# Reordering the gate/up stage of the feed-forward phases on the scalar and vector engines

A Trainium2 kernel in raw Bass, reviewed for correctness before it was run.

## The reference

~~~python
import math
import jax, jax.numpy as jnp
from jax import lax
import numpy as np
D_MODEL = 1024
BATCH = 1
SEQ = 256
DEPTH = 1
D_MIX = D_MODEL
ATT_WIDTH = D_MIX // 2
POOL_WIDTH = D_MIX - ATT_WIDTH
HEAD_DIM = 64
N_HEADS = ATT_WIDTH // HEAD_DIM
IDX_HEADS = 4
IDX_DIM = 64
IDX_ROPE_DIM = 32
INDEX_TOPK = 256
POOL_WINDOWS = (2, 4, 8, 16)
N_POOL_GROUPS = len(POOL_WINDOWS)
POOL_CH = POOL_WIDTH // N_POOL_GROUPS
D_FF = 2816
ROPE_THETA = 10000.0
NORM_EPS = 1e-6
Q_BLOCK = 128
IN_SPLITS = (ATT_WIDTH, ATT_WIDTH, ATT_WIDTH, IDX_HEADS * IDX_DIM, IDX_DIM, IDX_HEADS, POOL_WIDTH)
IN_COLS = sum(IN_SPLITS)
def rms_norm(x, g):
    xf = x.astype(jnp.float32)
    y = xf * lax.rsqrt(jnp.mean(xf * xf, axis=-1, keepdims=True) + NORM_EPS)
    return (y * g.astype(jnp.float32)).astype(x.dtype)
def rope(x, pos, rot_dim):
    half = rot_dim // 2
    inv = ROPE_THETA ** (-jnp.arange(half, dtype=jnp.float32) / half)
    ang = pos.astype(jnp.float32)[:, None] * inv[None, :]
    cos = jnp.cos(ang)[:, None, :]
    sin = jnp.sin(ang)[:, None, :]
    xr = x[..., :rot_dim].astype(jnp.float32)
    x1, x2 = xr[..., :half], xr[..., half:]
    rot = jnp.concatenate([x1 * cos - x2 * sin, x2 * cos + x1 * sin], axis=-1).astype(x.dtype)
    return jnp.concatenate([rot, x[..., rot_dim:]], axis=-1)
def swiglu(x, w_gate, w_up, w_down):
    return (jax.nn.silu(x @ w_gate) * (x @ w_up)) @ w_down
def dsa_attention(q, k, v, q_idx, k_idx, w_idx, top_k):
    B, S, H, Dh = q.shape
    nb = S // Q_BLOCK
    key_pos = jnp.arange(S)
    scale = Dh ** -0.5
    def to_blocks(a):
        return a.reshape((B, nb, Q_BLOCK) + a.shape[2:]).swapaxes(0, 1)
    def block(args):
        qb, qib, wb, posb = args
        rel = jax.nn.relu(jnp.einsum('bthd,bsd->bths', qib, k_idx).astype(jnp.float32))
        score = jnp.einsum('bth,bths->bts', wb.astype(jnp.float32), rel)
        causal = key_pos[None, :] <= posb[:, None]
        score = jnp.where(causal[None], score, -jnp.inf)
        _, idx = lax.top_k(score, top_k)
        valid = idx <= posb[None, :, None]
        k_sel = jax.vmap(lambda kk, ii: kk[ii])(k, idx)
        v_sel = jax.vmap(lambda vv, ii: vv[ii])(v, idx)
        logits = jnp.einsum('bthd,btkhd->bhtk', qb, k_sel).astype(jnp.float32) * scale
        logits = jnp.where(valid[:, None], logits, -jnp.inf)
        p = jax.nn.softmax(logits, axis=-1).astype(v.dtype)
        return jnp.einsum('bhtk,btkhd->bthd', p, v_sel)
    pos_blocks = jnp.arange(S).reshape(nb, Q_BLOCK)
    out = lax.map(block, (to_blocks(q), to_blocks(q_idx), to_blocks(w_idx), pos_blocks))
    return out.swapaxes(0, 1).reshape(B, S, H * Dh)
def multiscale_pool(u):
    B, S, _ = u.shape
    uf = u.astype(jnp.float32).reshape(B, S, N_POOL_GROUPS, POOL_CH)
    c = jnp.concatenate([jnp.zeros((B, 1, N_POOL_GROUPS, POOL_CH), jnp.float32),
                         jnp.cumsum(uf, axis=1)], axis=1)
    t = jnp.arange(S)
    outs = []
    for g, w in enumerate(POOL_WINDOWS):
        cg = c[:, :, g]
        c_lo = jnp.concatenate([jnp.zeros((B, w - 1, POOL_CH), jnp.float32), cg[:, :S + 1 - w]], axis=1)
        count = jnp.minimum(t + 1, w).astype(jnp.float32)[None, :, None]
        outs.append((cg[:, 1:] - c_lo) / count - uf[:, :, g])
    return jnp.stack(outs, axis=2).astype(u.dtype)
def first_inputs(seed: int = 0) -> dict:
    key = jax.random.key(seed)
    ks = jax.random.split(key, 20)
    f32 = jnp.float32
    def nrm(k, shape, fan_in):
        return jax.random.normal(k, shape, f32) * fan_in ** -0.5
    def gain(k, shape):
        return 1.0 + 0.02 * jax.random.normal(k, shape, f32)
    L = DEPTH
    return {
        "x": jax.random.normal(ks[0], (BATCH, SEQ, D_MODEL), f32),
        "ffn1_norm": gain(ks[1], (L, D_MODEL)),
        "ffn1_w_gate": nrm(ks[2], (L, D_MODEL, D_FF), D_MODEL),
        "ffn1_w_up": nrm(ks[3], (L, D_MODEL, D_FF), D_MODEL),
        "ffn1_w_down": nrm(ks[4], (L, D_FF, D_MODEL), D_FF),
        "mix_norm": gain(ks[5], (L, D_MODEL)),
        "w_in": nrm(ks[6], (L, D_MODEL, IN_COLS), D_MODEL),
        "q_norm": gain(ks[7], (L, HEAD_DIM)),
        "k_norm": gain(ks[8], (L, HEAD_DIM)),
        "pool_w": nrm(ks[9], (L, N_POOL_GROUPS, POOL_CH, POOL_CH), POOL_CH),
        "pool_scale": 0.5 + 0.05 * jax.random.normal(ks[10], (L, POOL_WIDTH), f32),
        "w_out": nrm(ks[11], (L, D_MIX, D_MODEL), D_MIX),
        "ffn2_norm": gain(ks[12], (L, D_MODEL)),
        "ffn2_w_gate": nrm(ks[13], (L, D_MODEL, D_FF), D_MODEL),
        "ffn2_w_up": nrm(ks[14], (L, D_MODEL, D_FF), D_MODEL),
        "ffn2_w_down": nrm(ks[15], (L, D_FF, D_MODEL), D_FF),
    }
def first_block(x, ffn1_norm, ffn1_w_gate, ffn1_w_up, ffn1_w_down, mix_norm, w_in,
              q_norm, k_norm, pool_w, pool_scale, w_out,
              ffn2_norm, ffn2_w_gate, ffn2_w_up, ffn2_w_down):
    B, S, _ = x.shape
    top_k = min(INDEX_TOPK, S // 4)
    pos = jnp.arange(S)
    split_points = list(np.cumsum(IN_SPLITS)[:-1])
    idx_scale = (IDX_HEADS ** -0.5) * (IDX_DIM ** -0.5)
    for l in range(DEPTH):
        x = x + 0.5 * swiglu(rms_norm(x, ffn1_norm[l]), ffn1_w_gate[l], ffn1_w_up[l], ffn1_w_down[l])
        h = rms_norm(x, mix_norm[l])
        proj = h @ w_in[l]
        q, k, v, qi, ki, wi, u = jnp.split(proj, split_points, axis=-1)
        q = rope(rms_norm(q.reshape(B, S, N_HEADS, HEAD_DIM), q_norm[l]), pos, HEAD_DIM)
        k = rope(rms_norm(k.reshape(B, S, N_HEADS, HEAD_DIM), k_norm[l]), pos, HEAD_DIM)
        v = v.reshape(B, S, N_HEADS, HEAD_DIM)
        qi = rope(qi.reshape(B, S, IDX_HEADS, IDX_DIM), pos, IDX_ROPE_DIM)
        ki = rope(ki.reshape(B, S, 1, IDX_DIM), pos, IDX_ROPE_DIM)[:, :, 0]
        wi = wi * idx_scale
        attn = dsa_attention(q, k, v, qi, ki, wi, top_k)
        pooled = jnp.einsum('bsgc,gcd->bsgd', multiscale_pool(u), pool_w[l])
        pooled = pooled.reshape(B, S, POOL_WIDTH) * pool_scale[l]
        x = x + jnp.concatenate([attn, pooled], axis=-1) @ w_out[l]
        x = x + 0.5 * swiglu(rms_norm(x, ffn2_norm[l]), ffn2_w_gate[l], ffn2_w_up[l], ffn2_w_down[l])
    return x
CHUNK = 128
A_WIDTH = D_MODEL
A_HEADS = 8
A_HEAD_DIM = A_WIDTH // A_HEADS
B_WIDTH = D_MODEL
B_GROUPS = 16
B_GROUP_DIM = B_WIDTH // B_GROUPS
CONV_WIDTH = 3
D_FF_2 = ((8 * D_MODEL // 3 + 127) // 128) * 128
N_IN = 2 * A_WIDTH + 3 * B_WIDTH + 2 * D_MODEL
EPS = 1e-6
def rmsnorm(x, g):
    x32 = x.astype(jnp.float32)
    y = x32 * lax.rsqrt(jnp.mean(x32 * x32, axis=-1, keepdims=True) + EPS)
    return y.astype(x.dtype) * g
def swiglu_2(h, w_in, w_out):
    gate, up = jnp.split(h @ w_in, 2, axis=-1)
    return (jax.nn.silu(gate) * up) @ w_out
def spatial_gating(u, v, norm_g, w_s, b_s):
    bsz, s, _ = v.shape
    v = rmsnorm(v, norm_g)
    v = v.reshape(bsz, s // CHUNK, CHUNK, A_HEADS, A_HEAD_DIM)
    v = jnp.einsum('hqp,bcphd->bcqhd', w_s, v) + b_s.T[None, None, :, :, None]
    return u * v.reshape(bsz, s, A_WIDTH)
def short_conv(t, w):
    s = t.shape[1]
    pad = CONV_WIDTH // 2
    tp = jnp.pad(t, ((0, 0), (pad, CONV_WIDTH - 1 - pad), (0, 0)))
    out = w[0] * tp[:, 0:s]
    for k in range(1, CONV_WIDTH):
        out = out + w[k] * tp[:, k:k + s]
    return out
def hybrid_mixer(h, w_in, sgu_norm, sgu_w, sgu_b, conv_w, w_proj_a, w_proj_b, w_out):
    z = h @ w_in
    za, zb, zg = jnp.split(z, [2 * A_WIDTH, 2 * A_WIDTH + 3 * B_WIDTH], axis=-1)
    u, v = jnp.split(jax.nn.gelu(za), 2, axis=-1)
    y_a = spatial_gating(u, v, sgu_norm, sgu_w, sgu_b) @ w_proj_a
    gate_b, gate_c, xb = jnp.split(zb, 3, axis=-1)
    y_b = (gate_b * short_conv(gate_c * xb, conv_w)) @ w_proj_b
    g_a, g_b = jnp.split(zg, 2, axis=-1)
    merged = jax.nn.sigmoid(g_a) * y_a + jax.nn.sigmoid(g_b) * y_b
    return merged @ w_out
def second_inputs(seed: int = 0) -> dict:
    key = jax.random.key(seed)
    ks = jax.random.split(key, 20)
    f32 = jnp.float32
    def nrm(k, shape, scale):
        return jax.random.normal(k, shape, f32) * scale
    def gain(k, shape):
        return 1.0 + 0.05 * jax.random.normal(k, shape, f32)
    return {
        "x": nrm(ks[0], (BATCH, SEQ, D_MODEL), 1.0),
        "ffn1_norm": gain(ks[1], (DEPTH, D_MODEL)),
        "ffn1_w_in": nrm(ks[2], (DEPTH, D_MODEL, 2 * D_FF_2), D_MODEL ** -0.5),
        "ffn1_w_out": nrm(ks[3], (DEPTH, D_FF_2, D_MODEL), D_FF_2 ** -0.5),
        "mix_norm": gain(ks[4], (DEPTH, D_MODEL)),
        "w_in": nrm(ks[5], (DEPTH, D_MODEL, N_IN), D_MODEL ** -0.5),
        "sgu_norm": gain(ks[6], (DEPTH, A_WIDTH)),
        "sgu_w": nrm(ks[7], (DEPTH, A_HEADS, CHUNK, CHUNK), CHUNK ** -0.5),
        "sgu_b": gain(ks[8], (DEPTH, A_HEADS, CHUNK)),
        "conv_w": nrm(ks[9], (DEPTH, CONV_WIDTH, B_WIDTH), CONV_WIDTH ** -0.5),
        "w_proj_a": nrm(ks[10], (DEPTH, A_WIDTH, D_MODEL), A_WIDTH ** -0.5),
        "w_proj_b": nrm(ks[11], (DEPTH, B_WIDTH, D_MODEL), B_WIDTH ** -0.5),
        "w_out": nrm(ks[12], (DEPTH, D_MODEL, D_MODEL), D_MODEL ** -0.5),
        "ffn2_norm": gain(ks[13], (DEPTH, D_MODEL)),
        "ffn2_w_in": nrm(ks[14], (DEPTH, D_MODEL, 2 * D_FF_2), D_MODEL ** -0.5),
        "ffn2_w_out": nrm(ks[15], (DEPTH, D_FF_2, D_MODEL), D_FF_2 ** -0.5),
        "final_norm": gain(ks[16], (D_MODEL,)),
    }
def second_block(x, ffn1_norm, ffn1_w_in, ffn1_w_out, mix_norm, w_in, sgu_norm, sgu_w,
              sgu_b, conv_w, w_proj_a, w_proj_b, w_out, ffn2_norm, ffn2_w_in,
              ffn2_w_out, final_norm):
    for l in range(DEPTH):
        x = x + 0.5 * swiglu_2(rmsnorm(x, ffn1_norm[l]), ffn1_w_in[l], ffn1_w_out[l])
        x = x + hybrid_mixer(rmsnorm(x, mix_norm[l]), w_in[l], sgu_norm[l], sgu_w[l],
                             sgu_b[l], conv_w[l], w_proj_a[l], w_proj_b[l], w_out[l])
        x = x + 0.5 * swiglu_2(rmsnorm(x, ffn2_norm[l]), ffn2_w_in[l], ffn2_w_out[l])
    return rmsnorm(x, final_norm)
def setup_inputs(seed=0):
    out = dict(first_inputs(seed))
    for name, value in second_inputs(seed + 1).items():
        if name != "x":
            out[name + "_2"] = value
    return out
def reference(
    x, ffn1_norm, ffn1_w_gate, ffn1_w_up, ffn1_w_down, mix_norm, w_in, q_norm, k_norm, pool_w,
    pool_scale, w_out, ffn2_norm, ffn2_w_gate, ffn2_w_up, ffn2_w_down, ffn1_norm_2, ffn1_w_in_2,
    ffn1_w_out_2, mix_norm_2, w_in_2, sgu_norm_2, sgu_w_2, sgu_b_2, conv_w_2, w_proj_a_2,
    w_proj_b_2, w_out_2, ffn2_norm_2, ffn2_w_in_2, ffn2_w_out_2, final_norm_2,
):
    x = first_block(
        x, ffn1_norm, ffn1_w_gate, ffn1_w_up, ffn1_w_down, mix_norm, w_in, q_norm, k_norm,
        pool_w, pool_scale, w_out, ffn2_norm, ffn2_w_gate, ffn2_w_up, ffn2_w_down,
    )
    return second_block(
        x, ffn1_norm_2, ffn1_w_in_2, ffn1_w_out_2, mix_norm_2, w_in_2, sgu_norm_2, sgu_w_2,
        sgu_b_2, conv_w_2, w_proj_a_2, w_proj_b_2, w_out_2, ffn2_norm_2, ffn2_w_in_2,
        ffn2_w_out_2, final_norm_2,
    )
_drawn_inputs = setup_inputs
def setup_inputs(seed=0):
    import zlib
    import numpy as np
    out = dict(_drawn_inputs(seed))
    spreads = {}
    factors = {'ffn1_norm': 2.995,
     'q_norm': 8.0,
     'k_norm': 8.0,
     'ffn2_norm': 6.077,
     'sgu_norm_2': 36.528,
     'sgu_b_2': 33.128,
     'ffn2_norm_2': 29.32,
     'pool_scale': 3.932,
     'ffn1_norm_2': 8.0,
     'mix_norm_2': 4.77}
    for name, (base, spread) in spreads.items():
        noise = np.random.default_rng([zlib.crc32(name.encode()), seed]).standard_normal(out[name].shape)
        drawn = base * np.exp(spread * noise) if base else spread * noise
        out[name] = __import__('jax').numpy.asarray(drawn.astype(out[name].dtype))
    for name, factor in factors.items():
        out[name] = (out[name] * factor).astype(out[name].dtype)
    return out
~~~

## The kernel before

This version passed the check below.

Parts that the change does not touch are left out, as marked.

~~~python
from contextlib import ExitStack
import numpy as np
import concourse.bass as bass
from concourse import mybir
F32 = mybir.dt.float32
F32R = mybir.dt.float32r
BF16 = mybir.dt.bfloat16
ALU = mybir.AluOpType
ACT = mybir.ActivationFunctionType
AX = mybir.AxisListType
P = 128
D = 1024
S = 256
KC = D // P
TT = S // P
FF = 2816
FC = FF // P
HEADS, HD = 8, 64
ATT = HEADS * HD
PAIRS = ATT // P
IH, ID, IROT = 4, 64, 32
TOPK = 64
POOLS = (2, 4, 8, 16)
THETA = 10000.0
EPS = 1e-6
SGU_HEADS = 8
CONV = 3
BW = 1024
HALF = BW // 2
RING = 4
IDX_W = IH * ID + ID + IH
IDX_K = BW // IDX_W
IDX_B = -(-KC // IDX_K)
TOK_K = BW // 512
TOK_B = KC // TOK_K
FFN_B = 3 * FC
UP_B = 2 * FC
LEAD = 6
LOOPED = FC - LEAD
MIX1_B = 4 * TOK_B + IDX_B + KC
CONV_B, GATE_B = 3 * KC, 4 * KC
MIX2_B = 2 * TOK_B + CONV_B + KC + GATE_B + KC
START = np.cumsum([0, FFN_B, MIX1_B, FFN_B, FFN_B, MIX2_B, FFN_B]).tolist()
BLOCKS = START[-1]
X_NEW = np.cumsum([0, KC, 4, KC, KC, 4, KC]).tolist()
COLS = {"ffn1": 0, "mix": 8, "ffn2": 16, "ffn1_2": 24, "mix_2": 32, "ffn2_2": 40, "final": 48, "sgu": 56,
        "conv": 64, "pool": 88}
NCOLS = 92
PHASE_GAIN = ["ffn1", "mix", "ffn2", "ffn1_2", "mix_2", "ffn2_2", "final"]
C_COS, C_SIN, C_ICOS, C_ISIN, C_ID, C_BAND = 0, 128, 256, 288, 320, 448
NCONST = 448 + 2 * 4 * 256
UNSEL, NEG, MASKED = -3.0e38, -2.0e38, -1.0e30
def build(nc, stream, x_in, cols_in, rows_in, const_in, sgu_w_in, pool_w_in, out):
    ctx = ExitStack()
    with ctx:
        def sb(name, shape, dt=F32):
            return ctx.enter_context(nc.sbuf_tensor(name, shape, dt))
        def sem(name):
            return ctx.enter_context(nc.semaphore(name))
# ... lines 60 to 133 left out
        pair = [ctx.enter_context(nc.psum_tensor(f"pair{i}", [P, 2, 512], F32)) for i in range(4)]
# ... lines 135 to 266 left out
        def _(pool):
# ... lines 268 to 270 left out
            def add_squares(p):
                for k in range(1, KC):
                    pool.wait_ge(x_sq_done, KC * p + k + 1)
                    if k > 1:
                        pool.wait_ge(x_sq_added, (KC - 1) * p + k - 1)
                    nc.gpsimd.tensor_tensor(x_sq[:, 0, :], x_sq[:, 0, :], x_sq[:, k, :], ALU.add).then_inc(x_sq_added, 1)
            def hidden_lo(e):
                for f in range(FC):
# ... lines 279 to 308 left out
            def sine_terms(a):
                for t in range(TT):
                    src, dst = heads_of(q_tok[:, 2 * a + t, :]), heads_of(qk_b[:, 2 * a + t, :])
                    for lo, hi in ((0, h), (h, 0)):
                        nc.gpsimd.tensor_tensor(dst[:, :, lo:lo + h], src[:, :, hi:hi + h],
                                                rope_s[:, a, t, lo:lo + h].unsqueeze(1).to_broadcast([P, HEADS, h]),
                                                ALU.mult).then_inc(qk_sin, 1)
            def terms_together(a):
                pool.wait_ge(qk_sin, 4 * (a + 1))
                pool.wait_ge(qk_cos, 2 * (a + 1))
                for t in range(TT):
                    nc.gpsimd.tensor_tensor(qk_b[:, 2 * a + t, :], qk_b[:, 2 * a + t, :], qk_a[:, 2 * a + t, :],
                                            ALU.add).then_inc(qk_roped, 1)
            pool.wait_ge(qk_normed, 1)
            cosine_terms(0)
            for t in range(TT):
                n = (t + 1) * P
                pool.wait_ge(score_done, t + 1)
                nc.gpsimd.affine_select(out=work[:, t, 0:n], in_=score[:, t, 0:n], compare_op=ALU.is_ge, fill=NEG,
                                        base=t * P, pattern=[[-1, n]], channel_multiplier=1).then_inc(score_masked, 1)
            sine_terms(0)
            terms_together(0)
            pool.wait_ge(qk_normed, 2)
            cosine_terms(1)
            sine_terms(1)
            terms_together(1)
            for t in range(TT):
                n = (t + 1) * P
                pool.wait_ge(sel_done, t + 1)
                nc.gpsimd.affine_select(out=bias[:, t, 0:n], in_=score[:, t, 0:n], compare_op=ALU.is_ge, fill=MASKED,
                                        base=t * P, pattern=[[-1, n]], channel_multiplier=1).then_inc(bias_done, 1)
            add_squares(2)
            hidden_lo(1)
            add_squares(3)
            hidden_lo(2)
            add_squares(4)
            for m in range(KC):
                pool.wait_ge(u_gelu, m + 1)
                pool.wait_ge(sg_done, m + 1)
                nc.gpsimd.tensor_tensor(u_s[:, m, :], u_s[:, m, :], sg[:, m, :], ALU.mult).then_inc(ya_done, 1)
            add_squares(5)
            hidden_lo(3)
        @block.scalar
        def _(act):
            def split(n, i=0, per=0):
                if n >= BLOCKS:
                    return
                slot = n % RING
                act.wait_ge(arrived[slot], 16 * (n // RING + 1) + 16 * (per // RING) * i)
                if n >= RING:
                    act.wait_ge(w_used, n - RING + 1 + per * i)
                nc.scalar.activation(w_hi[:, slot, :], w_raw[:, slot, :], ACT.Copy).then_inc(w_hi_done, 1)
            def square(p, k):
                nc.scalar.activation(x_sq[:, k, :], x[:, k, :], ACT.Square).then_inc(x_sq_done, 1)
            def input_hi(p, k):
                g = COLS[PHASE_GAIN[p]] + k
                nc.scalar.activation(x_hi[:, k, :], x[:, k, :], ACT.Identity, scale=cols[:, g:g + 1]).then_inc(x_hi_done, 1)
            def gained(k):
                g = COLS["final"] + k
                nc.scalar.activation(x[:, k, :], x[:, k, :], ACT.Identity, scale=cols[:, g:g + 1]).then_inc(x_gained, 1)
            def first_input():
                for c in range(4):
                    act.wait_ge(x_loaded[c], 16)
                    input_hi(0, 2 * c)
                    input_hi(0, 2 * c + 1)
                    if c == 1:
                        for n in range(2):
                            act.wait_ge(arrived[n], 16)
                            nc.scalar.activation(w_hi[:, n, HALF:BW], w_raw[:, n, HALF:BW], ACT.Copy).then_inc(w_hi_done, 1)
                    if 1 <= c < 3:
                        square(0, 2 * c - 2)
                        square(0, 2 * c - 1)
                split(2)
                for k in range(4, KC):
                    square(0, k)
            def paired_input(p):
                for c in range(4):
                    act.wait_ge(x_new, X_NEW[p - 1] + c + 1)
                    input_hi(p, 2 * c)
                    input_hi(p, 2 * c + 1)
                    if 1 <= c < 3:
                        square(p, 2 * c - 2)
                        square(p, 2 * c - 1)
                split(START[p] + 2)
                for k in range(4, KC):
                    square(p, k)
            def rms_root(p):
                act.wait_ge(ms_done, p + 1)
                nc.scalar.activation(root[:], ms[:], ACT.Sqrt).then_inc(root_done, 1)
            def ffn(e, n0, p):
                for b in range(3, 8):
                    split(n0 + b)
                rms_root(p)
                def fetch(f, j, i=0):
                    act.wait_ge(w_used, n0 + 2 * f + 2 + 8 * i)
                    nc.scalar.activation(low_s[:], pair[j][:, :, S:2 * S], ACT.Copy).then_inc(low_copied, 1)
                def gate(f):
                    act.wait_ge(gate_scaled, FC * e + 1 + f)
                    nc.scalar.activation(silu, gate_s, ACT.Silu).then_inc(silu_done, 1)
                def hidden(f, i=0):
                    act.wait_ge(hid_done, FC * e + 1 + f + 4 * i)
                    nc.scalar.activation(hid_hi[:, bass.ds(4 * i + f, 1), :], hid_b[:, f % 2, :].unsqueeze(1),
                                         ACT.Copy).then_inc(hid_hi_done, 1)
                def step(f, i=0):
                    fetch(f - 2, f % 4, i)
                    split(n0 + 2 * f + 2, i, 8)
                    split(n0 + 2 * f + 3, i, 8)
                    gate(4 * i + (f - 2))
                    hidden(f - 2, i)
                for f in range(2):
                    fetch(f, (f + 2) % 4)
                    split(n0 + 8 + f)
                    gate(f)
                    hidden(f)
                for f in range(4, LEAD):
                    step(f)
                with act.Fori(0, LOOPED // 4) as i:
                    for j in range(4):
                        step(LEAD + j, i)
                fetch(FC - 2, FC % 4)
                split(n0 + UP_B + 2)
                gate(FC - 2)
                hidden(FC - 2)
                fetch(FC - 1, (FC + 1) % 4)
                split(n0 + UP_B + 3)
                gate(FC - 1)
                hidden(FC - 1)
                def output(m):
                    act.wait_ge(x_new, X_NEW[p] + m + 1)
                    if p < 5:
                        input_hi(p + 1, m)
                    square(p + 1, m)
                    if p == 5:
                        act.wait_ge(x_sq_done, KC * 6 + m + 1)
                        gained(m)
                if p == 5:
                    act.wait_ge(spare_set, 1)
                    nc.scalar.activation(spare[:], zeros[:, 0:1], ACT.Sqrt).then_inc(spare_set, 1)
                for b in range(1, FC):
                    split(n0 + UP_B + b + 3)
                    for m in range(KC - 1):
                        if DOWN_LAST[m] == b - 1:
                            output(m)
                output(KC - 1)
            def attention_mixer(n0, p):
                for b in range(3, 6):
                    split(n0 + b)
                rms_root(p)
                for b in range(6, 10):
                    split(n0 + b)
                act.wait_ge(r_col_done, 1)
                def tokens_out(dst, src, used, done):
                    act.wait_ge(w_used, n0 + used)
                    for t in range(TT):
                        nc.scalar.activation(dst[t], src[t], ACT.Identity, scale=r_col[:, t:t + 1]).then_inc(done, 1)
                tokens_out([q_tok[:, 0, :], q_tok[:, 1, :]], [bank[4][:, :], bank[5][:, :]], 4, q_copied)
                split(n0 + 10)
                split(n0 + 11)
                tokens_out([q_tok[:, 2, :], q_tok[:, 3, :]], [bank[6][:, :], bank[7][:, :]], 8, q_copied)
                split(n0 + 12)
                split(n0 + 13)
                split(n0 + 14)
                act.wait_ge(w_used, n0 + 11)
                q_w = IH * ID
                for t in range(TT):
                    src, r = bank[t], r_col[:, t:t + 1]
                    nc.scalar.activation(idx_tok[:, t, 0:q_w + ID], src[:, 0:q_w + ID], ACT.Identity, scale=r)
                    nc.scalar.activation(idx_tok[:, t, q_w + ID:q_w + 2 * ID], src[:, q_w:q_w + ID], ACT.Identity, scale=r)
                    nc.scalar.activation(idx_w[:, t, :], src[:, q_w + ID:IDX_W], ACT.Identity,
                                         scale=r_col16[:, t:t + 1]).then_inc(idx_copied, 1)
                for a in range(2):
                    act.wait_ge(q_copied, 2 * a + 2)
                    nc.scalar.activation(qk_a[:, 2 * a:2 * a + 2, :], q_tok[:, 2 * a:2 * a + 2, :],
                                         ACT.Square).then_inc(qk_sq, 1)
                split(n0 + 15)
                split(n0 + 16)
                act.wait_ge(idx_T, 1)
                nc.scalar.activation(qiT[:].rearrange("p c s -> p (c s)"), bank[6][:, :], ACT.Copy).then_inc(idx_T_copied, 1)
                nc.scalar.activation(kiT[:], bank[7][:, 0:S], ACT.Copy).then_inc(idx_T_copied, 1)
                split(n0 + 17)
                act.wait_ge(qk_ms_done, 1)
                nc.scalar.activation(qk_root[:], qk_ms[:], ACT.Sqrt).then_inc(qk_root_done, 1)
                split(n0 + 18)
                tokens_out([u_tok[:, 0, :], u_tok[:, 1, :]], [bank[2][:, :], bank[3][:, :]], 15, u_copied)
                act.wait_ge(idx_dots, 1)
                for t in range(TT):
                    n = (t + 1) * P
                    for odd in range(2):
                        nc.scalar.activation(rel[:, t, odd::2, 0:n],
                                             bank[6 * t + odd][:, 0:2 * n].rearrange("p (h s) -> p h s", h=2),
                                             ACT.Relu).then_inc(rel_done, 1)
                split(n0 + 19)
                for g in range(4):
                    act.wait_ge(pool_mean, g // 2 + 1)
                    nc.scalar.activation(pool_in[:, g, :], bank[2 + g // 2][:, (g % 2) * S:(g % 2 + 1) * S],
                                         ACT.Copy).then_inc(pool_mean_copied, 1)
                split(n0 + 20)
                for g in range(4):
                    act.wait_ge(pool_out, g // 2 + 1)
                    nc.scalar.activation(mix_hi[:, PAIRS + g, :], bank[2 + g // 2][:, (g % 2) * S:(g % 2 + 1) * S],
                                         ACT.Identity, scale=cols[:, COLS["pool"] + g:COLS["pool"] + g + 1]
                                         ).then_inc(mix_hi_done, 1)
                split(n0 + 21)
                split(n0 + 22)
                tokens_out([v_tok[:, 0, 0:ATT], v_tok[:, 1, 0:ATT]], [bank[4][:, :], bank[5][:, :]], 19, v_copied)
                split(n0 + 23)
                for b in range(4):
                    act.wait_ge(qk_T, b + 1)
                    nc.scalar.activation((qT, kT)[b // 2][:, 2 * (b % 2):2 * (b % 2) + 2, :],
                                         bank[(6, 7, 4, 5)[b]][:].rearrange("p (c s) -> p c s", c=2),
                                         ACT.Copy).then_inc(qk_T_copied, 1)
                for s in range(1, HEADS + 4):
                    if s >= 4:
                        hd = s - 4
                        lo = hd % 2 * HD
                        act.wait_ge(pv_done, hd + 1)
                        nc.scalar.activation(mix_hi[lo:lo + HD, hd // 2, :], bank[7][lo:lo + HD, 0:S],
                                             ACT.Copy).then_inc(mix_hi_done, 1)
                    if 3 <= s <= HEADS + 2:
                        hd = s - 3
                        act.wait_ge(probT_done, hd + 1)
                        if hd >= 2:
                            act.wait_ge(pv_done, hd - 1)
                        nc.scalar.activation(probT[:, hd % 2, :], bank[6][:, 0:3 * P],
                                             ACT.Copy).then_inc(probT_copied, 1)
                    if s <= HEADS:
                        hd = s - 1
                        act.wait_ge(logits_read, 2 * hd + 2)
                        if hd >= 2:
                            act.wait_ge(probT_done, hd - 1)
                        for t in range(TT):
# ... lines 540 to 602 left out
                    for j in range(2):
                        b = n0 + 40 + 4 * j
                        split(b + 4, i, 8)
                        split(b + 5, i, 8)
                        act.wait_ge(gates_scaled, 2 * i + (j + 1))
                        nc.scalar.activation(sig, gates, ACT.Sigmoid).then_inc(sig_done, 1)
                        split(b + 6, i, 8)
                        act.wait_ge(merged_done, 2 * i + (j + 1))
                        nc.scalar.activation(mix_hi[:, bass.ds(2 * i + j, 1), :], merged.unsqueeze(1),
                                             ACT.Copy).then_inc(mix_hi_done, 1)
                        split(b + 7, i, 8)
                for b in range(76, 82):
                    split(n0 + b)
            act.dma_start(x[:, 0:2, :], x_in[:, 0:2, :]).then_inc(x_loaded[0], 16)
            act.dma_start(cols[:], cols_in).then_inc(cols_loaded, 16)
            act.dma_start(x[:, 2:4, :], x_in[:, 2:4, :]).then_inc(x_loaded[1], 16)
            act.wait_ge(filled, 1)
            nc.scalar.activation(spare[:], zeros[:, 0:1], ACT.Copy).then_inc(spare_set, 1)
            for n in range(2):
                act.wait_ge(half_arrived[n], 16)
                nc.scalar.activation(w_hi[:, n, 0:HALF], w_raw[:, n, 0:HALF], ACT.Copy).then_inc(half_hi_done, 1)
            act.wait_ge(cols_loaded, 16)
            first_input()
            ffn(0, START[0], 0)
            attention_mixer(START[1], 1)
            paired_input(2)
            ffn(1, START[2], 2)
            ffn(2, START[3], 3)
            gated_mixer(START[4], 4)
            paired_input(5)
            ffn(3, START[5], 5)
            act.wait_ge(ms_done, 7)
            nc.scalar.activation(end_root, end_ms, ACT.Sqrt).then_inc(root_done, 1)
        @block.vector
        def _(dve):
            steps = [0]
            def step(ins):
                steps[0] += 1
                ins.then_inc(dve_step, 1)
                dve.wait_ge(dve_step, steps[0])
            def split(n, i=0, per=0):
                if n >= BLOCKS:
                    return
                slot = n % RING
                dve.wait_ge(w_hi_done, n + 1 + per * i)
                nc.vector.tensor_tensor(w_lo[:, slot, :], w_raw[:, slot, :], w_hi[:, slot, :].bitcast(F32),
                                        ALU.subtract).then_inc(w_split, 1)
            def input_lo(p, k):
                g = COLS[PHASE_GAIN[p]]
                dve.wait_ge(x_hi_done, 8 * p + k + 1)
                nc.vector.scalar_tensor_tensor(x_lo[:, k, :], x[:, k, :], cols[:, g + k:g + k + 1],
                                               x_hi[:, k, :].bitcast(F32), ALU.mult, ALU.subtract).then_inc(x_split, 1)
            def residual(p):
                for c in range(4):
                    if c < 3:
                        dve.wait_ge(acc_done, 3 * (p // 3) + c + 1)
                    else:
                        dve.wait_ge(w_used, START[p + 1])
                    two = x[:, 2 * c:2 * c + 2, :].rearrange("p a s -> p (a s)")
                    nc.vector.tensor_tensor(two, bank[c][:, :], two, ALU.add).then_inc(x_new, 1)
                    if c:
                        input_lo(p + 1, 2 * c - 2)
                        input_lo(p + 1, 2 * c - 1)
                input_lo(p + 1, KC - 2)
                input_lo(p + 1, KC - 1)
                split(START[p + 1] + 2)
            def inv_root(ms_ap, root_ap, nt, r):
                step(nc.vector.reciprocal(r, root_ap))
                step(nc.vector.scalar_tensor_tensor(nt, ms_ap, -0.5, r, ALU.mult, ALU.mult))
                step(nc.vector.tensor_tensor(nt, nt, r, ALU.mult))
                return nc.vector.scalar_tensor_tensor(r, nt, 1.5, r, ALU.add, ALU.mult)
            def mean_square(p):
                dve.wait_ge(sumsq_done, p + 1)
                nc.vector.tensor_scalar(ms[:], bank[STAT[p]][:, 0:S], 1.0 / D, EPS, ALU.mult, ALU.add).then_inc(ms_done, 1)
            def inverse_root(p):
                dve.wait_ge(root_done, p + 1)
                inv_root(ms[:], root[:], newton[:], rstd[:]).then_inc(rstd_done, 1)
                dve.wait_ge(rstd_done, p + 1)
            def rms(p):
                mean_square(p)
                inverse_root(p)
            def token_scales(n):
                dve.wait_ge(rT_done, n)
                for t in range(TT):
                    last = nc.vector.tensor_copy(r_col[:, t:t + 1], bank[2][:, t * P:t * P + 1])
                    step(last)
                nc.vector.tensor_scalar(r_col16[:], r_col[:], IH ** -0.5 * ID ** -0.5, None,
                                        ALU.mult).then_inc(r_col_done, 1)
            def ffn(e, n0, p):
                for b in range(3, 7):
                    split(n0 + b)
                mean_square(p)
                split(n0 + 7)
                inverse_root(p)
                def add(f, j):
                    dve.wait_ge(low_copied, FC * e + 1 + f)
                    nc.vector.tensor_tensor(sum_s, pair[j][:, :, 0:S], low_s[:], ALU.add).then_inc(parts_added, 1)
                    dve.wait_ge(parts_added, FC * e + 1 + f)
                    nc.vector.tensor_tensor(gate_s, gate_s, rstd[:], ALU.mult).then_inc(gate_scaled, 1)
                def product(f, slot, reused=True):
                    dve.wait_ge(silu_done, FC * e + 1 + f)
                    if reused:
                        dve.wait_ge(hid_split, FC * e + f - 1)
                    nc.vector.tensor_tensor(hid_b[:, slot, :], silu, up_s, ALU.mult).then_inc(hid_done, 1)
                def step(f, i=0):
                    split(n0 + 2 * f + 2, i, 8)
                    add(4 * i + (f - 2), f % 4)
                    split(n0 + 2 * f + 3, i, 8)
                    product(4 * i + (f - 2), f % 2)
                for f in range(2):
                    add(f, (f + 2) % 4)
                    split(n0 + 8 + f)
                    product(f, f, e > 0)
                for f in range(4, LEAD):
                    step(f)
                with dve.Fori(0, LOOPED // 4) as i:
                    for j in range(4):
                        step(LEAD + j, i)
                split(n0 + UP_B + 2)
                add(FC - 2, FC % 4)
                product(FC - 2, FC % 2)
                add(FC - 1, (FC + 1) % 4)
                split(n0 + UP_B + 3)
                product(FC - 1, (FC + 1) % 2)
                def output(m):
                    if DOWN_ENDS[m]:
                        dve.wait_ge(w_used, n0 + UP_B + DOWN_LAST[m] + 1)
                    else:
                        dve.wait_ge(down_done, (KC - 2) * e + m + 1 - sum(DOWN_ENDS[:m]))
                    y_s = y_b[:, m % 2, :]
                    nc.vector.tensor_reduce(y_s, bank[m % 4].rearrange("p (a s) -> p s a", a=2), AX.X,
                                            ALU.add).then_inc(down_read, 1)
                    dve.wait_ge(down_read, KC * e + m + 1)
                    nc.vector.scalar_tensor_tensor(y_s, y_s, 0.5, rstd[:], ALU.mult, ALU.mult).then_inc(y_scaled, 1)
                    dve.wait_ge(y_scaled, KC * e + m + 1)
                    nc.vector.tensor_tensor(x[:, m, :], x[:, m, :], y_s, ALU.add).then_inc(x_new, 1)
                for b in range(1, FC):
                    split(n0 + UP_B + b + 3)
                    for m in range(KC - 1):
                        if DOWN_LAST[m] == b - 1:
                            output(m)
                        if DOWN_LAST[m] == b - 2 and p < 5:
                            input_lo(p + 1, m)
                output(KC - 1)
                if p < 5:
                    input_lo(p + 1, KC - 1)
            def attention_mixer(n0, p):
                for b in range(3, 6):
                    split(n0 + b)
                rms(p)
                for b in range(6, 10):
                    split(n0 + b)
                token_scales(1)
                for b in range(10, 15):
                    split(n0 + b)
                dve.wait_ge(idx_copied, 2)
                heads = idx_tok[:].rearrange("p t (h d) -> p t h d", d=ID)
                h = IROT // 2
                x1, x2 = heads[:, :, :, 0:h], heads[:, :, :, h:IROT]
                shape = [P, TT, IH + 2, h]
                cos = const[:, C_ICOS:C_ICOS + TT * h].rearrange("p (t d) -> p t d", t=TT).unsqueeze(2).to_broadcast(shape)
                sin = const[:, C_ISIN:C_ISIN + TT * h].rearrange("p (t d) -> p t d", t=TT).unsqueeze(2).to_broadcast(shape)
                t1, t2, t3, t4 = (idx_t[:, n] for n in range(4))
                nc.vector.tensor_tensor(t1, x1, cos, ALU.mult)
                nc.vector.tensor_tensor(t2, x2, sin, ALU.mult)
                nc.vector.tensor_tensor(t3, x2, cos, ALU.mult)
                step(nc.vector.tensor_tensor(t4, x1, sin, ALU.mult))
                nc.vector.tensor_tensor(x1, t1, t2, ALU.subtract).then_inc(idx_roped, 1)
                nc.vector.tensor_tensor(x2, t3, t4, ALU.add).then_inc(idx_roped, 1)
                split(n0 + 15)
                split(n0 + 16)
                for a in range(2):
                    dve.wait_ge(qk_sq, a + 1)
                    step(nc.vector.tensor_reduce(qk_ss[:, 16 * a:16 * a + 16],
                                                 qk_a[:, 2 * a:2 * a + 2, :].rearrange("p t (h d) -> p (t h) d", d=HD),
                                                 AX.X, ALU.add))
                nc.vector.tensor_scalar(qk_ms[:], qk_ss[:], 1.0 / HD, EPS, ALU.mult, ALU.add).then_inc(qk_ms_done, 1)
                split(n0 + 17)
                dve.wait_ge(qk_root_done, 1)
                step(inv_root(qk_ms[:], qk_root[:], qk_nt[:], qk_r[:]))
                for a in range(2):
                    heads = q_tok[:, 2 * a:2 * a + 2, :].rearrange("p t (h d) -> p (t h) d", d=HD)
                    nc.vector.tensor_tensor(heads, heads, qk_r[:, 16 * a:16 * a + 16].unsqueeze(2).to_broadcast([P, 16, HD]),
                                            ALU.mult).then_inc(qk_normed, 1)
                for hd in range(IH):
                    for t in range(TT):
                        n = (t + 1) * P
                        dst, w = score[:, t, 0:n], idx_w[:, t, hd:hd + 1]
                        if hd == 0:
                            dve.wait_ge(rel_done, 2 * t + 2)
                            last = nc.vector.tensor_scalar(dst, rel[:, t, hd, 0:n], w, None, ALU.mult)
                        else:
                            dve.wait_ge(score_sum, TT * hd + t - 1)
                            last = nc.vector.scalar_tensor_tensor(dst, rel[:, t, hd, 0:n], w, dst, ALU.mult, ALU.add)
                        last.then_inc(score_done if hd == IH - 1 else score_sum, 1)
                split(n0 + 18)
                def top_round(r):
                    for t in range(TT):
                        if r:
                            dve.wait_ge(top_taken, TT * (r - 1) + t + 1)
                        else:
                            dve.wait_ge(score_masked, t + 1)
                        nc.vector.max(top8[:, t, :], work[:, t, 0:(t + 1) * P]).then_inc(top_found, 1)
                    for t in range(TT):
                        dve.wait_ge(top_found, TT * r + t + 1)
                        nc.vector.match_replace(work[:, t, 0:(t + 1) * P], top8[:, t, :], work[:, t, 0:(t + 1) * P],
                                                UNSEL).then_inc(top_taken, 1)
                for r in range(4):
                    top_round(r)
                split(n0 + 19)
                for g in range(4):
                    dve.wait_ge(mix_hi_done, 2 * (g // 2) + 2)
                    nc.vector.scalar_tensor_tensor(mix_lo[:, PAIRS + g, :],
                                                   bank[2 + g // 2][:, (g % 2) * S:(g % 2 + 1) * S],
                                                   cols[:, COLS["pool"] + g:COLS["pool"] + g + 1],
                                                   mix_hi[:, PAIRS + g, :].bitcast(F32), ALU.mult,
                                                   ALU.subtract).then_inc(mix_split, 1)
                top_round(4)
                split(n0 + 20)
                top_round(5)
                top_round(6)
                split(n0 + 21)
                top_round(7)
                for t in range(TT):
                    dve.wait_ge(top_taken, TOPK // 8 * TT - 1 + t)
                    nc.vector.tensor_scalar(score[:, t, 0:(t + 1) * P], work[:, t, 0:(t + 1) * P], UNSEL, MASKED,
                                            ALU.not_equal, ALU.mult).then_inc(sel_done, 1)
                for b in range(22, 24):
                    split(n0 + b)
                dve.wait_ge(bias_done, 2)
                for s in range(1, HEADS + 4):
                    if s <= HEADS:
                        hd = s - 1
                        dve.wait_ge(logits_done, hd + 1)
                        for t in range(TT):
                            n = (t + 1) * P
                            nc.vector.tensor_tensor_reduce(logit[:, hd % 2, t, 0:n], bank[4 + hd % 2][:, t * P:t * P + n],
                                                           bias[:, t, 0:n], -HD ** -0.5, -MASKED, ALU.add, ALU.min,
                                                           neg1[:, hd, t:t + 1]).then_inc(logits_read, 1)
                    if s >= 4:
# ... lines 843 to 859 left out
            def gated_mixer(n0, p):
# ... lines 861 to 870 left out
                with dve.Fori(0, 2) as i:
                    for j in range(4):
# ... lines 873 to 886 left out
                        for k in (1, 2):
                            dve.wait_ge(conv_mid, 3 * m + k)
                            nc.vector.scalar_tensor_tensor(conv_a, conv_in[:, k:S + k], tap(k), conv_a, ALU.mult,
                                                           ALU.add).then_inc(conv_mid, 1)
                        dve.wait_ge(conv_mid, 3 * m + 3)
                        nc.vector.tensor_tensor(conv_y, conv_a, gb_s, ALU.mult).then_inc(conv_done, 1)
# ... lines 893 to 897 left out
                dve.wait_ge(v_sq, 2)
                nc.vector.tensor_scalar(v_ss[:, 1, :], v_ss[:, 0, :], 1.0 / D, EPS, ALU.mult, ALU.add).then_inc(v_ms_done, 1)
                dve.wait_ge(v_root_done, 1)
                step(inv_root(v_ss[:, 1, :], v_ss[:, 2, :], v_ss[:, 3, :], v_ss[:, 4, :]))
# ... lines 902 to 917 left out
                for m in range(KC):
                    nc.vector.scalar_tensor_tensor(
                        sg[:, m, :].rearrange("p (c q) -> p c q", c=TT),
                        acc(m).rearrange("p (c q) -> p c q", c=TT), cols[:, COLS["sgu"] + m:COLS["sgu"] + m + 1],
                        rows[:, 2 * HD + m * P:2 * HD + (m + 1) * P].unsqueeze(1).to_broadcast([P, TT, P]),
                        ALU.mult, ALU.add).then_inc(sg_done, 1)
                u_scale(4)
                split(n0 + 40)
# ... lines 926 to 939 left out
                with dve.Fori(0, 4) as i:
                    for j in range(2):
# ... lines 942 to 953 left out
                        dve.wait_ge(branch_done, m + 1)
                        nc.vector.tensor_tensor(merged, branch[:, 0:S], branch[:, S:2 * S], ALU.add).then_inc(merged_done, 1)
                        dve.wait_ge(mix_hi_done, m + (4 + HEADS + 1))
                        nc.vector.tensor_tensor(mix_lo[:, bass.ds(m, 1), :], merged.unsqueeze(1),
# ... lines 958 to 981 left out
            dve.wait_ge(sumsq_done, 7)
            nc.vector.tensor_scalar(end_ms, bank[4][:, 0:TT], 1.0 / D, EPS, ALU.mult, ALU.add).then_inc(ms_done, 1)
            dve.wait_ge(root_done, 7)
            step(inv_root(end_ms, end_root, end_nt, end_r))
# ... lines 986 to 1292 left out
DOWN_LAST = [((m + 1) * FC - 1) // KC for m in range(KC)]
DOWN_ENDS = [((m + 1) * FC) % KC == 0 for m in range(KC)]
STAT = [3, 3, 3, 3, 3, 3, 4]
WARM = 16
# ... lines 1297 to 1308 left out
def _chunks(w):
    return w.reshape(-1, P, BW)
def _ffn(gate, up, down):
    g, u = _features(gate), _features(up)
    d = down.reshape(FC, P, KC, P).transpose(2, 0, 1, 3).reshape(FC, KC, P, P).transpose(0, 2, 1, 3).reshape(FC, P, BW)
    return np.concatenate([np.stack([w[f] for f in range(FC) for w in (g, u)]), d])
# ... lines 1315 to 1336 left out
def kernel(**inputs):
# ... lines 1338 to 1374 left out
    args = [nc.dram_tensor(k, v.shape, F32, kind="ExternalInput").ap() for k, v in arrays.items()]
    args.append(nc.dram_tensor("out", (P, KC, S), F32, kind="ExternalOutput").ap())
# ... lines 1377 to 1381 left out
~~~

## The change

The change software-pipelines the gate/up half of each feed-forward phase. The scalar engine now fetches the low partial sums of tile g before it rounds the hidden tile g-1, and each gate sits between the two weight splits. The vector engine starts a step with the partial-sum addition and places the product between its splits. Both engines should spend less time waiting on each other, with the same arithmetic and the same totals on every semaphore.

~~~diff
--- before.py
+++ after.py
@@ -410,29 +410,32 @@
                     nc.scalar.activation(hid_hi[:, bass.ds(4 * i + f, 1), :], hid_b[:, f % 2, :].unsqueeze(1),
                                          ACT.Copy).then_inc(hid_hi_done, 1)
                 def step(f, i=0):
                     fetch(f - 2, f % 4, i)
+                    hidden(f - 3, i)
                     split(n0 + 2 * f + 2, i, 8)
+                    gate(4 * i + (f - 2))
                     split(n0 + 2 * f + 3, i, 8)
-                    gate(4 * i + (f - 2))
-                    hidden(f - 2, i)
-                for f in range(2):
-                    fetch(f, (f + 2) % 4)
-                    split(n0 + 8 + f)
-                    gate(f)
-                    hidden(f)
+                fetch(0, 2)
+                split(n0 + 8)
+                gate(0)
+                fetch(1, 3)
+                hidden(0)
+                split(n0 + 9)
+                gate(1)
                 for f in range(4, LEAD):
                     step(f)
                 with act.Fori(0, LOOPED // 4) as i:
                     for j in range(4):
                         step(LEAD + j, i)
                 fetch(FC - 2, FC % 4)
+                hidden(FC - 3)
                 split(n0 + UP_B + 2)
                 gate(FC - 2)
+                fetch(FC - 1, (FC + 1) % 4)
                 hidden(FC - 2)
-                fetch(FC - 1, (FC + 1) % 4)
+                gate(FC - 1)
                 split(n0 + UP_B + 3)
-                gate(FC - 1)
                 hidden(FC - 1)
                 def output(m):
                     act.wait_ge(x_new, X_NEW[p] + m + 1)
                     if p < 5:
@@ -704,27 +707,29 @@
                     if reused:
                         dve.wait_ge(hid_split, FC * e + f - 1)
                     nc.vector.tensor_tensor(hid_b[:, slot, :], silu, up_s, ALU.mult).then_inc(hid_done, 1)
                 def step(f, i=0):
+                    add(4 * i + (f - 2), f % 4)
                     split(n0 + 2 * f + 2, i, 8)
-                    add(4 * i + (f - 2), f % 4)
+                    product(4 * i + (f - 2), f % 2)
                     split(n0 + 2 * f + 3, i, 8)
-                    product(4 * i + (f - 2), f % 2)
-                for f in range(2):
-                    add(f, (f + 2) % 4)
-                    split(n0 + 8 + f)
-                    product(f, f, e > 0)
+                add(0, 2)
+                split(n0 + 8)
+                product(0, 0, e > 0)
+                add(1, 3)
+                split(n0 + 9)
+                product(1, 1, e > 0)
                 for f in range(4, LEAD):
                     step(f)
                 with dve.Fori(0, LOOPED // 4) as i:
                     for j in range(4):
                         step(LEAD + j, i)
+                add(FC - 2, FC % 4)
                 split(n0 + UP_B + 2)
-                add(FC - 2, FC % 4)
                 product(FC - 2, FC % 2)
                 add(FC - 1, (FC + 1) % 4)
+                product(FC - 1, (FC + 1) % 2)
                 split(n0 + UP_B + 3)
-                product(FC - 1, (FC + 1) % 2)
                 def output(m):
                     if DOWN_ENDS[m]:
                         dve.wait_ge(w_used, n0 + UP_B + DOWN_LAST[m] + 1)
                     else:
~~~

## The check

The check is the build for the chip, then a run in the instruction-level simulator with its race detector on. The run must end, and the outputs must be finite and agree with the reference within bounds. The ways it can end:

A. it passes
B. a data race: two accesses to the same memory (SBUF, PSUM or DRAM) that nothing orders, a PSUM bank conflict among them
C. a semaphore race: a wait that different increments can meet, or an increment or clear that is not ordered with a wait and can change what the wait sees
D. deadlock or hang: instructions wait on each other for ever, whether the build finds the cycle, the simulator stops, or the run times out
E. NaN or inf turns up in an output or on the way
F. wrong values: finite, but they differ from the reference by more than the check allows
G. a read of memory that was never written or still holds another tile's data, or an access out of bounds
H. the build refuses the kernel: no space, an operand or instruction that the hardware rules do not allow, or a check of the builder such as low-precision accumulation
I. the chip stops the program with an error

## The review, before the run

The letter g names a feed-forward tile; `step(f)` handles g = f-2.

**Counts and indices.** The scalar engine now calls `hidden(0)` in the prologue, 1 and 2 in steps 4 and 5, 3 to 18 in the loop (`4*i + 3+j`), then 19, 20 and 21 in the tail. That is 22 calls in order. The slot `(f-3) % 2` agrees with the parity used by `product`. Splits stay in order: 8, 9, 10 to 13, 14 to 45, 46, 47. Gates and fetches each cover 0 to 21. Safe.

**Deadlock.** The scalar order for tile g is fetch(g), hidden(g-1), split(2g+6), gate(g), split(2g+7). The vector order is add(g), split(2g+6), product(g), split(2g+7).
- hidden(g-1) needs product(g-1), which precedes add(g) and needs gate(g-1).
- split(2g+6) needs `w_used` of 2g+3, so block 2g+2 must be consumed; its vector split came two steps earlier.
- product(g) needs `hid_split` for g-2, and hidden(g-2) is already issued.
- In the tail, product(21) precedes vector split(47), and scalar split(47) precedes hidden(21).

No cycle is visible.

**`low_s`.** One buffer. fetch(g) follows gate(g-1), whose wait on `gate_scaled` proves that add(g-1) has read it. The tail keeps `gate(FC - 2)` before `fetch(FC - 1, ...)`. Safe.

**`silu`.** gate(g) still follows hidden(g-1), which waits for `hid_done` from product(g-1), the previous reader. Safe.

**`hid_b`, `hid_hi`.** Two slots, guarded by `dve.wait_ge(hid_split, FC * e + f - 1)`. `hidden_lo` is only partly visible, but the count it supplies has not changed meaning. Safe.

**PSUM pairs.** vector split(2g) now follows add(g-3), where it used to follow add(g-4). Any tensor-engine order drawn from `w_split` is therefore no weaker. Safe.

**`sum_s`, the place that deserves the least trust.** `add` writes the whole of `sum_s` with no buffer index. `product` reads `up_s`, which by its use is the up half of that tile. So add(g) overwrites what product(g-1) reads, and both run on the vector engine.

Before the change a semaphore chain ordered the two. product(g-1) incremented `hid_done`, hidden(g-1) waited for it, fetch(g) came after hidden(g-1), and add(g) waited for `low_copied` from fetch(g).

Now fetch(g) comes before hidden(g-1). Take the first case, e = 0. `product(0, 0, e > 0)` reads `up_s`, and `add(1, 3)` then waits for `low_copied >= 2`. That increment comes from `fetch(1, 3)`, which waits for `w_used >= 4` and stands behind gate(0). gate(0) needs only `gate_scaled` from add(0). None of these depends on product(0). In the loop, the vector split(2g+5) waits for `w_hi_done` from a scalar split that does not depend on product(g-1) either. Only program order separates the read from the overwrite.

The gate half stays covered: product(g-1) waits for `silu_done`, so the scalar engine has finished reading `gate_s`, and the in-place scaling is covered by gate(g-1)'s wait.

Whether program order is enough is the open question. The Trainium skill's VectorE page says the drain between vector instructions is not a data-visibility fence; what it measured is read-after-write, so it does not settle an overwrite. The kernel itself treats this case as needing a wait. `gained` overwrites `x[:, m, :]` only after `act.wait_ge(x_sq_done, KC * 6 + m + 1)`, a wait on the scalar engine's own earlier read. `y_b`, which in the visible code only the vector engine touches, has two slots. No visible passing code relies on bare program order for an overwrite.

**Values and build.** Operands, shapes and dtypes are unchanged. In-order execution would give the same numbers, so wrong values are unlikely.

Chances: A 0.36, B 0.55, C 0.02, D 0.03, E 0.005, F 0.015, G 0.01, H 0.005, I 0.005.

Forecast: B

## The result

The version failed with a data race.

~~~text
RaceCondition: Single-core race (core 0)
WRITE(tmp) without proper synchronization with prior op READ(tmp) which is DVE instruction #27, but this WRITE is only synchronized with DVE instructions through #25.
Prior Instruction I-2333 : DVE TensorTensor wait:S[silu_done]>=1 out=[dt.float32@hid_b_set:[[512, 128], [1, 256]]] in=[dt.float32@tmp_set+512:[[1024, 128], [1, 256]], dt.float32@tmp_set+256:[[1024, 128], [1, 256]]] op=AluOpType.mult  update:S[hid_done]++1
Current Instruction I-2335 : DVE TensorTensor wait:S[low_copied]>=2 out=[dt.float32@tmp_set:[[1024, 128], [1, 512]]] in=[dt.float32@pair3_set:[[1024, 128], [512, 2], [1, 256]], dt.float32@low_s_set:[[512, 128], [1, 512]]] op=AluOpType.add  update:S[parts_added]++1
~~~

## The repair

A later version passed the same check. Against the failing version:

~~~diff
--- before.py
+++ after.py
@@ -691,34 +691,36 @@
                     step(last)
                 nc.vector.tensor_scalar(r_col16[:], r_col[:], IH ** -0.5 * ID ** -0.5, None,
                                         ALU.mult).then_inc(r_col_done, 1)
             def ffn(e, n0, p):
                 for b in range(3, 7):
                     split(n0 + b)
                 mean_square(p)
                 split(n0 + 7)
                 inverse_root(p)
-                def add(f, j):
+                def add(f, j, reused=True):
+                    if reused:
+                        dve.wait_ge(hid_done, FC * e + f)
                     dve.wait_ge(low_copied, FC * e + 1 + f)
                     nc.vector.tensor_tensor(sum_s, pair[j][:, :, 0:S], low_s[:], ALU.add).then_inc(parts_added, 1)
                     dve.wait_ge(parts_added, FC * e + 1 + f)
                     nc.vector.tensor_tensor(gate_s, gate_s, rstd[:], ALU.mult).then_inc(gate_scaled, 1)
                 def product(f, slot, reused=True):
                     dve.wait_ge(silu_done, FC * e + 1 + f)
                     if reused:
                         dve.wait_ge(hid_split, FC * e + f - 1)
                     nc.vector.tensor_tensor(hid_b[:, slot, :], silu, up_s, ALU.mult).then_inc(hid_done, 1)
                 def step(f, i=0):
                     add(4 * i + (f - 2), f % 4)
                     split(n0 + 2 * f + 2, i, 8)
                     product(4 * i + (f - 2), f % 2)
                     split(n0 + 2 * f + 3, i, 8)
-                add(0, 2)
+                add(0, 2, e > 0)
                 split(n0 + 8)
                 product(0, 0, e > 0)
                 add(1, 3)
                 split(n0 + 9)
                 product(1, 1, e > 0)
                 for f in range(4, LEAD):
                     step(f)
                 with dve.Fori(0, LOOPED // 4) as i:
                     for j in range(4):
~~~

## Which parts matter

Each of these was run through the same check:

- only the part of the repair at lines 700 to 700 (from `def add(f, j):`) of the failing version: passed the check

## Why

`sum_s` is a single buffer. `add(f, j)` writes all of it: the tool shows `out=[dt.float32@tmp_set:[[1024, 128], [1, 512]]]`. The product reads two slices, `tmp_set+512` and `tmp_set+256`. By the order of the operands in `silu, up_s`, the first is `silu` and the second is `up_s`. So `up_s` is the second half of what `add` writes, and each add overwrites what the previous tile's product reads. Both run on the vector engine.

The earlier version ordered the two by way of the scalar engine. product(g-1) incremented `hid_done`, `hidden` for g-1 waited for it, the fetch for g stood behind that `hidden`, and add(g) waited on `low_copied` from that fetch.

The change put the fetch in front of `hidden`: in `step`, `fetch(f - 2, f % 4, i)` now precedes `hidden(f - 3, i)`. The prologue has `fetch(1, 3)` before `hidden(0)`, and the tail has `fetch(FC - 1, (FC + 1) % 4)` before `hidden(FC - 2)`. The chain is gone.

The report is the first such pair. The product with `wait:S[silu_done]>=1` is `product(0, 0, e > 0)` at e = 0. The add with `wait:S[low_copied]>=2`, which reads `pair3_set`, is `add(1, 3)`. The second `low_copied` increment comes from `fetch(1, 3)`, which stands behind `gate(0)`. That gate waits for `gate_scaled`, which the multiply of `add(0, 2)` increments. On the vector engine the order is then that multiply, the subtraction of `split(n0 + 8)`, and the product. If the tool's numbers count these three in sequence, they are #25, #26 and #27. That agrees with "only synchronized with DVE instructions through #25" and with a read in #27. The lines before `ffn(0, ...)` are partly left out, so absolute numbers cannot be counted.

Later tiles have the same shape, since the fetch for g depends on add(g-1) through gate(g-1) and not on product(g-1). The message names one pair, so this is a reading of the code.

The repair adds `dve.wait_ge(hid_done, FC * e + f)` to `add`. product(f-1) brings `hid_done` to FC·e + f, so add(1) at e = 0 waits for a count of 1, which `product(0, ...)` supplies. This is a cure: the wait is met only when the reader has completed. It waits on an earlier instruction of the same engine, so it adds no cycle, and it leaves the scalar engine's new order in place.

The run of parts decides the rest. The change at line 700 alone passed. The edit `add(0, 2, e > 0)` only drops a wait. At e = 0, f = 0 that wait would be `hid_done >= 0`, which is always met. At e > 0 the wait stays either way.

Putting each fetch back behind `hidden` would also restore the old chain; not run. The vector engine's reordering does not by itself break that chain, but it was not run with the old scalar order. No run shows whether the wait is needed at f = 0 for e > 0.

## On a chip

Nothing shown settles whether a chip would give wrong values. The Trainium skill's VectorE page says the drain after a vector instruction is a start-to-start gap and not a data-visibility fence, but what it measured stale is a read after a write, while this is a write after a read. The add starts at the gate half and writes the up half last, so harm looks unlikely, but that rests on the access patterns and not on a measurement.

## The review in hindsight

The review was right, in both the letter and the place. The deciding step was to ask what had ordered product(g-1) before add(g) in the old version, and to find that the chain ran through `hidden`, which the change moves behind the fetch: "Now fetch(g) comes before hidden(g-1)."

It then traced the first case with numbers: `product(0, 0, e > 0)`, then `add(1, 3)` with `low_copied >= 2`, then `fetch(1, 3)` behind gate(0), which needs only add(0). That is the pair the tool names.

The 0.36 left on a pass came from one question, whether program order on one engine counts as ordering for an overwrite. The review answered it from the kernel's own habit, such as the wait on `x_sq_done` before `gained`, and that evidence pointed the right way. There is no real flaw to name.

## What to carry to other kernels

When a wait or a consumer is moved later to overlap work, list every ordering that the old chain carried, not only the one it was written for. Here the wait for the hidden tile also protected a single-buffered sum from its next overwrite, and the race detector did not accept program order on the vector engine in its place. Here writer and reader share an engine, and a wait on the reader's own completion count, `dve.wait_ge(hid_done, FC * e + f)`, restored the order and the check passed.
